# A change to a kernel

A Trainium2 kernel in raw Bass. Each change is traced through the code before it is run; then its result is given, and at the end why.

## The inputs

From the reference program:

~~~python
D_MODEL = 1024
BATCH = 1
SEQ = 512
DEPTH = 2
N_MIXERS = 2
HEAD_DIM = 64
A_Q_HEADS = 12
A_KV_HEADS = 4
A_GROUP = A_Q_HEADS // A_KV_HEADS
WINDOW = 128
BLOCK = 128
SPAN = BLOCK + 2 * WINDOW
B_HEADS = 12
GRID_W = 64
NB_ROWS_MAX = 8
NB_COLS = 16
MEM_HEADS = 4
MEM_LEN = 256
N_BUCKETS = 32
MAX_DISTANCE = 128
D_FF = -(-8 * D_MODEL // (3 * 256)) * 256
RMS_EPS = 1e-6
A_IN = (A_Q_HEADS + 2 * A_KV_HEADS + MEM_HEADS) * HEAD_DIM
B_IN = (3 * B_HEADS + MEM_HEADS) * HEAD_DIM
MIX_WIDTH = (A_Q_HEADS + MEM_HEADS) * HEAD_DIM
NEG = -1e30
DEPTH_2 = 1
CHUNK = 64
RWKV_HEAD_DIM = 64
RWKV_WIDTH = D_MODEL
RWKV_HEADS = RWKV_WIDTH // RWKV_HEAD_DIM
CONV_WIDTH = D_MODEL
CONV_KERNEL = 31
DECAY_LORA = D_MODEL // 16
A_LORA = D_MODEL // 16
V_LORA = D_MODEL // 32
G_LORA = D_MODEL // 8
D_FF_2 = -(-8 * D_MODEL // (3 * 256)) * 256
N_IN_COLS = 3 * RWKV_WIDTH + 2 * CONV_WIDTH + 2 * D_MODEL
LN_EPS = 1e-5
GN_EPS = 64e-5
_drawn_inputs = setup_inputs
def setup_inputs(seed=0):
    out = dict(first_inputs(seed))
    for name, value in second_inputs(seed + 1).items():
        if name != "x":
            out[name + "_2"] = value
    return out
def setup_inputs(seed=0):
    import zlib
    import numpy as np
    out = dict(_drawn_inputs(seed))
    spreads = {}
    factors = {'sink_a': 8.0,
     'post_ffn_norm_2': 3.04,
     'decay_w1_2': 3.373,
     'decay_w2_2': 3.676,
     'gn_w_2': 4.063,
     'gn_b_2': 48.262,
     'conv_b_2': 8.0,
     'conv_ln_b_2': 36.916,
     'conv_ln_w_2': 5.798}
    for name, (base, spread) in spreads.items():
        noise = np.random.default_rng([zlib.crc32(name.encode()), seed]).standard_normal(out[name].shape)
        drawn = base * np.exp(spread * noise) if base else spread * noise
        out[name] = __import__('jax').numpy.asarray(drawn.astype(out[name].dtype))
    for name, factor in factors.items():
        out[name] = (out[name] * factor).astype(out[name].dtype)
    return out
~~~

## The kernel

This version passes the check below. Parts that the changes do not touch are left out, as marked.

~~~python
import numpy as np
import concourse.bass as bass
from concourse import mybir
from contextlib import ExitStack
P = 128
D = 1024
KD = D // P
TOK = 512
NT = TOK // P
HD = 64
HEADS = 12
MEM = 256
# ... lines 13 to 86 left out
def build(nc, t, out, scratch):
# ... lines 88 to 91 left out
    with ctx:
# ... lines 93 to 96 left out
        sg = Signals()
# ... lines 98 to 174 left out
        u_r, u_k, u_v, u_w, u_kk, u_b = (at(f"u_{n}", [P, KD, TOK], big + i * unit)
# ... lines 176 to 198 left out
        ps = ctx.enter_context(nc.psum_tensor("ps", [P, 8, 512], f32))
# ... lines 200 to 261 left out
        for which in RKV_ORDER:
            dense(l, wr, D * which, KD)
        dense(linear("z", 8), wr, 5120, 16)
        dense(linear("conv_out", 9), t["w_conv_out_2"][0], 0, KD)
# ... lines 266 to 268 left out
        L = {}
        panels = []
        g = 0
        for l in linears:
# ... lines 273 to 276 left out
            l.p1 = len(panels)
            L[l.name] = l
        last_reader = {}
        for l in linears:
            if l.version is not None:
                last_reader[l.version] = l.p1
        used, hi_done, lo_done = sg["panel_used"], sg["w_hi_ready"], sg["w_lo_ready"]
# ... lines 284 to 286 left out
        def units(layer):
            lst = []
            for tile in range(8):
                for e in range(2):
                    for blk in range(NT):
# ... lines 292 to 300 left out
                        elif layer == 0:
                            head = 2 * tile + e
                            par, i = (head // 3) % 2, (head // 6) * 3 + head % 3
                            b = 64 * par
                            lo_k, hi_k = max(0, blk - 1), min(NT, blk + 2)
                            u["from"] = (par, qT[:, i, :])
# ... lines 307 to 358 left out
        def parts(kind, half, i, bank):
# ... lines 360 to 363 left out
            if kind in ("tri", "lv"):
                return [(wk[{"lv": "xx"}.get(kind, kind)][:, hs, :], src)]
# ... lines 366 to 368 left out
                        for cb in range(2) for e in range(2)]
            name, other = {"v": ("uv", 1), "b_tok": ("bk", 0), "k_tok": ("bk", 1)}[kind]
            return [(wk[name][side(cb ^ other), cb, hs, :], src[side(cb)]) for cb in range(2)]
        bank_out = [sg[f"bank_out{i}"] for i in range(8)]
        def half_out(eng, kind, i, half):
            m = product_at[(kind, i)]
            eng.wait_ge(bank_out[2 * (m % 4) + half], m // 4 + 1)
        def product_out(eng, kind, i):
            half_out(eng, kind, i, 0)
            half_out(eng, kind, i, 1)
        vec_loads = []
        i = 0
        while i < len(VECS):
            name = VECS[i]
            cnt = VECS.count(name)
            if name == "r_k_2":
                rows = t[name][0].rearrange("(c e) n -> c (e n)", e=2)
            else:
                a = t[name] if len(t[name].shape) == 2 else t[name][0]
                rows = a.rearrange("v (c p) -> (v c) p", p=P)
            r0, done = i * KD, 0
            while done < cnt * KD:
                m = min(cnt * KD - done, P - (r0 + done) % P)
                vec_loads.append((vec_rows[(r0 + done) % P:(r0 + done) % P + m, (r0 + done) // P, :],
                                  rows[done:done + m, :]))
                done += m
            i += cnt
        taps_rows = t["conv_dw_2"][0].rearrange("v (c p) -> (v c) p", p=P)
        vec_loads.append((vec_rows[:, 2, :], taps_rows[0:P, :]))
        vec_loads.append((vec_rows[0:TAPS * KD - P, 3, :], taps_rows[P:TAPS * KD, :]))
        tmp_flat = [at(f"tmpf{i}", [P, TOK], x_off + 2112 * i)[:, :] for i in range(10)]
# ... lines 400 to 409 stand in the diff
            inv = tmp_flat[2 * (c % 2) + 1]
            r, kk = (u[:, c, :].rearrange("p (n t) -> p n t", t=C) for u in (u_r, u_kk))
            nc.vector.tensor_tensor(r, r, d[:, :, 1:C + 1], ALU.mult)
            dve.wait_ge(sg["b_ready"], c + 1)
            nc.vector.scalar_tensor_tensor(kk, kk, -1.0, d[:, :, 0:C], ALU.mult, ALU.mult)
            nc.vector.tensor_tensor(u_k[:, c, :], u_k[:, c, :], inv, ALU.mult).then_inc(sg["k_tilde"], 1)
        @block.sync
        def _(sp):
            rp = scratch["rpb_rows"]
            n_rpb = rp.shape[1]
            window = HEADS * 8 * 31
            for p, pan in enumerate(panels):
                if p >= 4:
                    sp.wait_ge(lo_done, p - 3)
                if p == L["mk1"].p0:
                    sp.wait_ge(sg["tvec_ready"], 1)
                    sp.dma_start(scratch["tvec"], tvec_s[:, None, :].broadcast_to([HEADS, 16, 512])
                                 ).then_inc(sg["tvec_out"], 16)
                if p == L["q0"].p0 + 4:
                    sp.wait_ge(sg["tvec_out"], 16)
                    sp.wait_ge(hl, 24)
                    tv = scratch["tvec"]
                    for b in range(8):
                        sp.dma_start(bias_a[b:P:8, :, :],
                                     bass.AP(tv.tensor, tv.offset + 127 - b, [[504, 16], [512 * 16, HEADS], [1, SPAN_A]])
                                     ).then_inc(sg["bias_a_ready"], 16)
                r = p - L["gu0"].p0 - 6
                if r == 0:
                    sp.dma_start(bass.AP(rp.tensor, rp.offset, [[n_rpb, 16], [window + 16, 9], [1, 16]]),
                                 bass.AP(t["rpb"].tensor, t["rpb"].offset, [[0, 16], [0, 9], [1, 16]])
                                 ).then_inc(sg["rpb_copied"], 16)
# ... lines 441 to 447 left out
                if r == 0:
                    sp.wait_ge(used, L["down0"].p1)
# ... lines 450 to 470 left out
        def _(pool):
            nxt = [0]
            def split_lo(upto):
                while nxt[0] < min(upto, len(panels)):
                    p = nxt[0]
                    pan = panels[p]
                    if pan.scale is not None:
                        pool.wait_ge(loaded[p % 4], loaded_at[p])
                        for k in range(KD):
                            for half in range(2):
                                mu = vec("mu_wag_2", k, half if pan.scale == "wa" else 2)
                                r = raw[:, p % 4, k, 64 * half:64 * half + 64]
                                last = nc.gpsimd.tensor_scalar(r, r, mu, None, ALU.mult)
                        last.then_inc(sg["raw_scaled"], 1)
                    pool.wait_ge(hi_done, p + 1)
                    if p >= 2:
                        pool.wait_ge(used, p - 1)
# ... lines 488 to 490 left out
            for n in ("mk0", "mv0", "mk1", "mv1", "q0", "k0", "v0"):
                split_lo(L[n].p1)
            split_lo(L["qm0"].p1 + 2)
            def attention(layer):
# ... lines 495 to 502 left out
                def widen(tile):
                    for e in range(2):
                        b, src = ul[8 * tile + 4 * e]["from"]
                        ins = nc.gpsimd.tensor_scalar(q_wide[:, e, tile, :], src, head_ones[:, 64 * b:64 * b + 1], None, ALU.mult)
                    ins.then_inc(sg["q_wide_ready"], 1)
                pool.wait_ge(used, last_reader[2 if layer == 0 else 5])
# ... lines 509 to 513 left out
                    put_sink(i)
            added = [0]
            def add_residual(name, src):
                split_lo(L[name].p1 + 2)
                for c in range(KD):
                    added[0] += 1
                    pool.wait_ge(sg["post_scaled"], added[0])
                    nc.gpsimd.tensor_tensor(x_res[:, c, :], x_res[:, c, :], src[:, c, :], ALU.add
                                            ).then_inc(sg["x_new"], 1)
            pool.wait_ge(sg["sink_loaded"], 16)
            attention(0)
            add_residual("out0", mix_out)
            split_lo(L["gu0"].p1)
            add_residual("down0", h_out)
            split_lo(L["qm1"].p1 + 2)
            attention(1)
            add_residual("out1", mix_out)
            split_lo(L["gu1"].p1)
            add_residual("down1", h_out)
            split_lo(lora.p0 + 2)
            pool.wait_ge(sg["x_new"], 8 * 5)
            pool.dma_start(scratch["x"], x_res[:, :, :]).then_inc(sg["x_out"], 16)
            pool.dma_start(wa2[0:64, :], t["decay_w2_2"][0]).then_inc(sg["w2a2_loaded"], 16)
            pool.dma_start(wa2[64:128, :], t["a_2_2"][0]).then_inc(sg["w2a2_loaded"], 16)
            split_lo(lora.p1)
            pool.wait_ge(sg["x_out"], 16)
            pool.dma_start(starts[:, :], t["chunk_starts"]).then_inc(sg["starts_loaded"], 16)
            for n in ("conv_in", "rkv"):
                split_lo(L[n].p1)
            split_lo(L["z"].p0 + 1)
            def b_of(c):
                pool.wait_ge(sg["rk_ready"], c + 1)
# ... lines 546 to 552 stand in the diff
                                        ).then_inc(sg["b_tilde"], 1)
            for i in range(3 * KD):
                split_lo(L["z"].p0 + i + 2)
                freed(pool, L["z"].g0 + i)
                dst = scratch["z"][i] if i < 2 * KD else scratch["conv"][i - 2 * KD]
                pool.dma_start(dst, z_t[i % 2]).then_inc(sg[f"z_out{i % 2}"], 16)
                p = i - KS - 4
                if 0 <= p < NP:
                    for c in (2 * p, 2 * p + 1):
                        b_of(c)
                    for c in (2 * p, 2 * p + 1):
                        bonus_of(c)
# ... lines 565 to 576 stand in the diff
                for half in range(2):
                    half_out(pool, "labT", j, half)
                    for cb in range(2):
                        w = wk["lab_eye"][side(cb), half::2, C * cb:C * cb + C]
                        ins = nc.gpsimd.tensor_tensor(w, w, masks[side(cb), M_EYE:M_EYE + 1, :].broadcast_to([64, 8, C]), ALU.add)
                    ins.then_inc(sg["lab_eye"], 1)
                pool.wait_ge(sg["lab_eye"], 2 * j + 2)
                for half in range(2):
                    for cb in range(2):
                        b = (side(cb), slice(8 * half, 8 * half + 8), slice(C * cb, C * cb + C))
                        ins = nc.gpsimd.tensor_tensor(wk["triT"][b], wk["lab_eye"][b],
                                                      masks[side(cb), M_UP:M_UP + 1, :].broadcast_to([64, 8, C]), ALU.mult)
                    ins.then_inc(sg["triT_first"], 1)
            product_out(pool, "ys", NC - 1)
            for c in range(KD):
                pool.dma_start(u_v[:, c, :], scratch["bonus"][c]).then_inc(sg["bonus_in"], 16)
            for par in range(2):
                pool.wait_ge(sg[f"z_out{par}"], 16 * 3 * KD // 2)
            for c in range(KD):
                pool.dma_start(u_kk[:, c, :], scratch["z"][c]).then_inc(sg["merge_in"], 16)
                pool.dma_start(u_w[:, c, :], scratch["z"][KD + c]).then_inc(sg["merge_in"], 16)
                pool.dma_start(u_b[:, c, :], scratch["conv"][c]).then_inc(sg["merge_in"], 16)
            pool.dma_start(x_res[:, :, :], scratch["x"]).then_inc(sg["x_in_again"], 16)
            for c in range(KD):
                split_lo(L["rwkv_out"].p0 + c + 2)
                pool.wait_ge(sg["z_sig"], 2 * (c + 1))
                nc.gpsimd.tensor_tensor(u_b[:, c, :], u_b[:, c, :], u_w[:, c, :], ALU.mult).then_inc(sg["conv_gated"], 1)
            split_lo(L["rwkv_out"].p1)
            split_lo(L["out2"].p1)
            pool.wait_ge(sg["x_in_again"], 16)
            add_residual("out2", u_r)
            split_lo(L["gu2"].p1)
            add_residual("down2", h_out)
        @block.scalar
        def _(act):
# ... lines 612 to 618 left out
            def split_hi(upto):
                while nxt[0] < min(upto, len(panels)):
# ... lines 621 to 626 left out
                    if p >= 2:
                        act.wait_ge(used, p - 1)
# ... lines 629 to 631 left out
            def groups(name):
                l = L[name]
                for i in range(l.groups):
                    last = l.p0 + (i + 1) * l.per_group
                    split_hi(last + 1)
                    act.wait_ge(used, last)
# ... lines 638 to 665 left out
            def prenorm(version, x_count, gain):
                squares(x_res, pre_sq, sg["x_new"], x_count)
                std()
                act.wait_ge(used, last_reader[version - 1])
                high(version, h_sq, gain)
            def prenorm_late(version, x_count, gain, name):
                act.wait_ge(used, last_reader[version - 1])
# ... lines 673 to 699 left out
            def attention(layer):
# ... lines 701 to 721 left out
                act.wait_ge(used, last_reader[2 if layer == 0 else 5])
# ... lines 723 to 779 left out
            act.wait_ge(used, last_reader[0])
# ... lines 781 to 821 left out
            for i, b in groups("rkv"):
                which, c = RKV_ORDER[i // KD], i % KD
                nc.scalar.activation((u_r, u_k, u_v)[which][:, c, :], ps[:, b, :], ACT.Copy,
                                     scale=omu[:, which, c:c + 1]).then_inc(sg["rkv_own_part"], 1)
            def silu_of(c):
                act.wait_ge(sg["conv_scaled"], c + 1)
                nc.scalar.activation(u_w[:, c, :], u_kk[:, c, :], ACT.Silu, scale=vec("conv_ln_w_2", c),
                                     bias=vec("conv_ln_b_2", c)).then_inc(sg["t_ready"], 1)
            def a_of(c):
                act.wait_ge(sg["pre_a"], c + 1)
                nc.scalar.activation(u_b[:, c, :], ps[:, 7, :], ACT.Sigmoid, bias=vec("a_0_2", c)
                                     ).then_inc(sg["a_ready"], 1)
            def kk_of(c):
                act.wait_ge(sg["t_ready"], KD * 4 + c + 1)
                nc.scalar.activation(u_kk[:, c, :], u_k[:, c, :], ACT.Copy, scale=vec("k_k_2", c))
                if c >= 4:
                    act.wait_ge(sg["kk_sums"], c // 2 - 1)
                nc.scalar.activation(tmp_flat[c % 4], u_k[:, c, :], ACT.Square, scale=vec("k_k_2", c)
                                     ).then_inc(sg["kk_sq"], 1)
            def kk_norm_of(p):
                act.wait_ge(sg["kk_sums"], p + 1)
                if p >= 2:
                    act.wait_ge(sg["kk_rec"], p - 1)
                nc.scalar.activation(head_stat[:, p % 2, 0, :], ps[:, 4, 0:16], ACT.Sqrt).then_inc(sg["kk_norm"], 1)
            def w_of(c):
                act.wait_ge(sg["pre_w"], c + 1)
                act.wait_ge(hl, KD * 9 + c + 1)
                nc.scalar.activation(u_w[:, c, :], ps[:, 4 + c % 3, :], ACT.Sigmoid,
                                     bias=vec("decay_w0_2", c)).then_inc(sg["w_sig"], 1)
            def decay_of(c):
                act.wait_ge(sg["cum_ready"], c + 1)
                if c >= 2:
                    act.wait_ge(sg["k_tilde"], c - 1)
                    act.wait_ge(sg["b_tilde"], c - 1)
                cum = u_w[:, c, :].rearrange("p (n t) -> p n t", t=C)
                nc.scalar.activation(tmp[2 * (c % 2)][:, :, 1:C + 1], cum, ACT.Exp, scale=-DECAY).then_inc(sg["decay"], 1)
                nc.scalar.activation(tmp_flat[2 * (c % 2) + 1], u_w[:, c, :], ACT.Exp, scale=DECAY).then_inc(sg["decay"], 1)
                nc.scalar.activation(decay_end[:, c, :], cum[:, :, C - 1], ACT.Exp, scale=-DECAY).then_inc(sg["decay"], 1)
            def staged(i, b):
                if i >= 2:
# ... lines 862 to 878 stand in the diff
                    kk_of(2 * (i - KS) + 1)
                if 0 <= i - KS - 1 < NP:
                    kk_norm_of(i - KS - 1)
                if i == min(EXP_SLOTS):
                    act.wait_ge(sg["temps_free"], 1)
                for c in W_SLOTS.get(i, ()):
                    w_of(c)
                for c in EXP_SLOTS.get(i, ()):
                    decay_of(c)
            act.wait_ge(sg["x_out"], 16)
            for i, b in groups("z"):
                staged(i, b)
                beside(i)
            act.wait_ge(used, last_reader[8])
            high(9, u_w)
# ... lines 894 to 901 stand in the diff
                if kind not in ("v", "b_tok", "k_tok", "tri", "triT", "lv", "u", "ys"):
                    continue
                act.wait_ge(sg["product_done"], 2 * m + 2)
                bank = 2 * (m % 4) + 1
                if kind == "ys":
                    nc.scalar.activation(u_r[:, :, i * C:(i + 1) * C], ps[:, bank, :].rearrange("p (c n) -> p c n", n=C),
                                         ACT.Copy).then_inc(bank_out[bank], 1)
                    continue
                for dst, src in parts(kind, 1, i, bank):
                    ins = nc.scalar.activation(dst, src, ACT.Copy)
                ins.then_inc(bank_out[bank], 1)
            for c in range(KD + 3):
                if c < KD:
                    act.wait_ge(sg["y_centered"], c + 1)
                    nc.scalar.activation(u_k[:, c, :], u_r[:, c, :], ACT.Square).then_inc(sg["y_sq"], 1)
                if c >= 2 and c < KD + 2:
                    act.wait_ge(sg["y_sq_sums"], c - 1)
                    if c >= 4:
                        act.wait_ge(sg["y_rec"], c - 3)
                    nc.scalar.activation(head_stat[:, c % 2, 0, 0:8], ps[:, (6, 2)[c % 2], 0:8], ACT.Sqrt,
                                         scale=1.0 / HD, bias=eps[:, 2:3]).then_inc(sg["y_std"], 1)
            act.wait_ge(sg["merge_in"], 16 * 3 * KD)
            for c in range(KD):
                act.wait_ge(sg["t_ready"], n["t"] + c + 1)
                nc.scalar.activation(h_hi[:, c, :], u_r[:, c, :], ACT.Copy).then_inc(hh, 1)
                for gate in (u_kk, u_w):
                    nc.scalar.activation(gate[:, c, :], gate[:, c, :], ACT.Sigmoid).then_inc(sg["z_sig"], 1)
            n["t"] += KD
            for i, b in groups("rwkv_out"):
                pass
            act.wait_ge(used, last_reader[10])
# ... lines 933 to 941 left out
        def _(dve):
# ... lines 943 to 964 left out
            def low(version, src, gain=None, width=TOK):
                for c in range(KD):
                    dve.wait_ge(hh, KD * version + c + 1)
                    a, hi, lo = src[:, c, 0:width], h_hi[:, c, 0:width].bitcast(f32), h_lo[:, c, 0:width]
                    if gain:
                        nc.vector.scalar_tensor_tensor(lo, a, gain(c), hi, ALU.mult, ALU.subtract).then_inc(hl, 1)
                    else:
                        nc.vector.tensor_tensor(lo, a, hi, ALU.subtract).then_inc(hl, 1)
            def low_of_chunk(version, src, gain, c):
                dve.wait_ge(hh, KD * version + c + 1)
                nc.vector.scalar_tensor_tensor(h_lo[:, c, :], src[:, c, :], gain(c), h_hi[:, c, :].bitcast(f32),
                                               ALU.mult, ALU.subtract).then_inc(hl, 1)
            def residual(post, late=None):
# ... lines 978 to 982 left out
                for c in range(KD + 3):
                    if post and c < KD:
                        freed(dve, L[name].g0 + c)
                        nc.vector.scalar_tensor_tensor(src[:, c, :], src[:, c, :], gain(c), ps[:, 5, :],
                                                       ALU.mult, ALU.mult).then_inc(sg["post_scaled"], 1)
                    if c >= 3 and late:
                        low_of_chunk(late[0], x_res, late[1], c - 3)
            def prenorm(post, version, gain, permuted=False):
# ... lines 991 to 993 left out
                for c in range(KD + 1):
                    if c < KD:
# ... lines 996 to 999 left out
                        nc.vector.tensor_tensor(o, a, b, ALU.mult).then_inc(sg["t_ready"], 1)
                    if c >= 1:
                        low_of_chunk(version, h_sq, gain, c - 1)
            def ffn(post, version, gain, tag):
# ... lines 1004 to 1007 left out
                n["copies"] = n.get("copies", 0) + 1
# ... lines 1009 to 1014 left out
                for f in range(KF):
                    g = l.g0 + 2 * f
                    dve.wait_ge(used, l.p0 + 2 * f + 1)
                    nc.vector.tensor_tensor(silu[:, f % 2, :], ps[:, g % 4, :], spread_s[:, :], ALU.mult
# ... lines 1019 to 1022 left out
                    dve.wait_ge(used, l.p0 + 2 * f + 2)
                    nc.vector.tensor_tensor(hid[:, f % 2, :], ps[:, (g + 1) % 4, :], spread_s[:, :], ALU.mult
# ... lines 1025 to 1027 left out
                    nc.vector.tensor_tensor(hid[:, f % 2, :], hid[:, f % 2, :], silu[:, f % 2, :], ALU.mult
# ... lines 1029 to 1031 left out
            def attention(layer):
# ... lines 1033 to 1035 left out
                def normalise(tile):
# ... lines 1037 to 1039 left out
                    nc.vector.tensor_tensor(tok_out[:, k, :, :], ps[:, 6 + k, :].rearrange("p (u d) -> p u d", d=HD),
                                            row_sum[:, k, :].unsqueeze(2).broadcast_to([P, 8, HD]), ALU.mult
# ... lines 1042 to 1083 left out
            for c in range(KD):
                nc.vector.tensor_tensor(mem_t[:, c, :], memT[:, c, :], ps[:, 5, 0:MEM], ALU.mult
                                        ).then_inc(sg["t_ready"], 1)
            low(0, mem_t, lambda c: vec("norm_mem", c, 0), MEM)
# ... lines 1088 to 1093 left out
            for i in range(3):
                v = (V0["mu_rkv_2"] + i) * KD
                nc.vector.tensor_scalar(omu[:, i, :], vecs[:, v:v + KD], -1.0, 1.0, ALU.mult, ALU.add)
            v = V0["k_a_2"] * KD
            nc.vector.tensor_scalar(omu[:, 3, :], vecs[:, v:v + KD], -1.0, 1.0, ALU.mult, ALU.add
                                    ).then_inc(sg["omu_ready"], 1)
            low(1, mem_t, lambda c: vec("norm_mem", c, 1), MEM)
# ... lines 1101 to 1117 left out
            for i in range(2):
                g = L["lora"].g0 + 2 * i
                dve.wait_ge(used, L["lora"].p0 + 2 * i + 2)
# ... lines 1121 to 1128 left out
            def conv(count):
                for _ in range(count):
                    k = taken[0]
                    if k >= len(conv_steps):
                        return
                    c, s = conv_steps[k]
                    acc = ps[:, 6 + c % 2, :]
                    if s == 0:
                        freed(dve, L["conv_in"].g0 + 2 * c + 1)
                        if c >= 2:
                            dve.wait_ge(sg["conv_step"], k - 1)
                        nc.vector.tensor_scalar(acc, u_w[:, c, :], tap(TAPS - 1, c), vec("conv_b_2", c),
                                                ALU.mult, ALU.add).then_inc(sg["conv_step"], 1)
                    else:
                        dve.wait_ge(sg["conv_step"], k - 1)
                        last = s == TAPS - 1
                        if last:
                            nc.vector.tensor_copy(u_kk[:, c, 0:s], acc[:, 0:s])
                        nc.vector.scalar_tensor_tensor(u_kk[:, c, s:TOK] if last else acc[:, s:TOK], u_w[:, c, 0:TOK - s],
                                                       tap(TAPS - 1 - s, c), acc[:, s:TOK], ALU.mult, ALU.add
                                                       ).then_inc(sg["conv_step"], 1)
                    taken[0] += 1
            for c in range(KD):
                g = L["conv_in"].g0 + 2 * c + 1
                freed(dve, g - 1)
                dve.wait_ge(used, L["conv_in"].p0 + 2 * c + 2)
                nc.vector.tensor_tensor(u_w[:, c, :], ps[:, g % 4, :], gate_t[c % 2], ALU.mult
                                        ).then_inc(bank_free[g % 4], 1)
                if c:
                    conv(14)
            dve.wait_ge(sg["omu_ready"], 1)
            for i in range(3 * KD):
                which, c = RKV_ORDER[i // KD], i % KD
                g = L["rkv"].g0 + i
                u = (u_r, u_k, u_v)[which]
# ... lines 1164 to 1170 stand in the diff
                for c in range(1, KD):
                    ready(c)
                    a = src[:, 0, :] if c == 1 else acc
                    o = u_w[:, 0, :] if c == KD - 1 else acc
                    ins = nc.vector.tensor_tensor(o, src[:, c, :], a, ALU.add)
                    if c < KD - 1:
                        link(ins)
                ins.then_inc(sg["conv_sum"], 1)
            dve.wait_ge(sg["conv_step"], len(conv_steps))
            add_up(u_kk, lambda c: None)
            spread()
            for c in range(KD):
                nc.vector.tensor_tensor(u_kk[:, c, :], u_kk[:, c, :], ps[:, 5, :], ALU.subtract
                                        ).then_inc(sg["conv_centered"], 1)
            add_up(u_w, lambda c: dve.wait_ge(sg["conv_sq"], c + 1))
            rstd()
            spread()
            for c in range(KD):
                nc.vector.tensor_tensor(u_kk[:, c, :], u_kk[:, c, :], ps[:, 5, :], ALU.mult
                                        ).then_inc(sg["conv_scaled"], 1)
            def kk_inverse(p):
                norm, inv = head_stat[:, p % 2, 0, :], head_stat[:, p % 2, 1, :]
                dve.wait_ge(sg["kk_norm"], p + 1)
                link(nc.vector.tensor_scalar(norm, norm, 1e-12, None, ALU.max))
                if p >= 2:
                    dve.wait_ge(sg["kk_spread"], 2 * p - 2)
                nc.vector.reciprocal(inv, norm).then_inc(sg["kk_rec"], 1)
            def kk_and_k(c):
                dve.wait_ge(sg["kk_spread"], c + 1)
# ... lines 1200 to 1206 stand in the diff
                    dve.wait_ge(sg["rk_sums"], c - 1)
                nc.vector.scalar_tensor_tensor(b, u_r[:, c, :], vec("r_k_2", c), u_k[:, c, :], ALU.mult, ALU.mult
# ... lines 1209 to 1221 stand in the diff
                if 0 <= p < NP:
                    kk_and_k(2 * p)
                    kk_and_k(2 * p + 1)
                    bonus_of(2 * p)
                if 0 <= i - KS - 1 < NP:
                    kk_inverse(i - KS - 1)
# ... lines 1228 to 1233 stand in the diff
                    dve.wait_ge(sg["w_sig"], c + 1)
                    nc.vector.tensor_tensor_scan(u_w[:, c, :], starts[:, :], u_w[:, c, :], 0.0, ALU.mult, ALU.add
# ... lines 1236 to 1245 stand in the diff
            dve.wait_ge(sg["cleared"], 2)
            def heads(bank, r):
                return ps[r, bank, :].rearrange("p (h n) -> p h n", n=C)
            def mask(i, r):
                return masks[r, i:i + 1, :].broadcast_to([r.stop - r.start, 8, C])
            for m, (kind, i) in enumerate(products):
                banks = (2 * (m % 4), 2 * (m % 4) + 1)
                for half in range(2):
                    hs = slice(8 * half, 8 * half + 8)
                    if half == 1 and kind not in ("labT", "lakT", "mrbT", "mrkT", "tri_first", "z", "x"):
                        continue
                    dve.wait_ge(sg["product_done"], 2 * m + half + 1)
                    bank = banks[half]
                    if kind in ("labT", "lakT", "mrbT", "mrkT"):
                        for cb in range(2):
                            block = cb if kind in ("labT", "mrbT") else 1 - cb
                            r = side(block)
                            if kind == "labT":
                                dst = wk["lab_eye"][r, half::2, C * cb:C * cb + C]
                            else:
                                dst = wk["lak" if kind == "lakT" else "mrbk"][r, cb, half::2, :]
                            mk = M_STRICT if kind in ("labT", "lakT") else M_INCL
                            ins = nc.vector.tensor_tensor(dst, heads(bank, r), mask(mk, r), ALU.mult)
                    elif kind in ("tri_first", "z"):
                        mk, dst = (M_LOW, wk["tri"]) if kind == "tri_first" else (M_LOW + i[1], wk["z"])
                        ins = nc.vector.tensor_tensor(dst[:, hs, :], heads(bank, slice(0, P)), mask(mk, slice(0, P)), ALU.mult)
                    elif kind == "x":
                        if half == 0:
                            product_out(dve, "lv", i // 2)
                        r = side(i % 2)
                        ins = nc.vector.tensor_tensor(wk["xx"][r, hs, :], heads(bank, r), wk["xx"][r, hs, :], ALU.add)
                    elif kind == "ys":
                        for e in range(2):
                            s = state[side(e), :, HD * e:HD * e + HD]
                            link(nc.vector.tensor_tensor(s, s, heads(bank, side(e)), ALU.add))
                            ins = nc.vector.tensor_tensor(s, s, decay_end[side(e), :, i:i + 1].broadcast_to([64, KD, C]),
                                                          ALU.mult)
# ... lines 1283 to 1287 left out
            for c in range(KD + 4):
                if c < KD:
                    dve.wait_ge(sg["y_sums"], c + 1)
                    nc.vector.scalar_tensor_tensor(u_r[:, c, :], ps[:, 4 + c % 2, :], -1.0 / HD, u_r[:, c, :], ALU.mult,
# ... lines 1292 to 1298 left out
                if c >= 4:
# ... lines 1300 to 1302 left out
                    nc.vector.scalar_tensor_tensor(y, y, vec("gn_w_2", k), ps[:, (3, 7)[k % 2], :], ALU.mult, ALU.mult
# ... lines 1304 to 1307 left out
                    link(nc.vector.scalar_tensor_tensor(y, u_v[:, k, :], vec("gn_b_2", k), y, ALU.add, ALU.add))
                    dve.wait_ge(sg["gate_done"], k + 1)
                    nc.vector.tensor_tensor(y, y, ps[:, k % 2, :], ALU.mult).then_inc(sg["t_ready"], 1)
            low(10, u_r)
            for c in range(KD):
                g = L["rwkv_out"].g0 + c
                dve.wait_ge(used, L["rwkv_out"].p0 + c + 1)
                dve.wait_ge(sg["z_sig"], 2 * c + 1)
                nc.vector.tensor_tensor(u_kk[:, c, :], ps[:, g % 4, :], u_kk[:, c, :], ALU.mult
# ... lines 1317 to 1320 left out
            low(11, u_kk)
# ... lines 1322 to 1327 left out
        def _(pe):
# ... lines 1329 to 1367 left out
            def project(name, width=TOK, between=None, sums=None):
                l = L[name]
                for i in range(l.groups):
# ... lines 1371 to 1373 left out
                    for q in range(l.per_group):
# ... lines 1375 to 1379 left out
                        for k in range(pan.kc):
# ... lines 1381 to 1395 left out
                            if sums is not None and i == 0:
                                if end:
                                    last.then_inc(used, 1)
# ... lines 1399 to 1402 left out
                        else:
                            last.then_inc(used, 1)
# ... lines 1405 to 1516 left out
            prenorm()
            project("q0")
            project("k0")
            values("v0")
            project("qm0")
            attention(0)
            project("out0")
            residual(mix_sq)
            ffn("0")
            prenorm()
            project("q1")
            project("k1")
            values("v1")
            project("qm1")
            attention(1)
            project("out1")
            residual(mix_sq)
            ffn("1")
            prenorm()
            project("lora")
            project("conv_in")
            project("rkv")
            def conv_sums(count):
                pe.wait_ge(sg["conv_sum"], count)
                chunk_sums(u_w[:, 0, :], True, True)
            def pre_a(c):
                if c == 0:
                    pe.wait_ge(sg["w2a2_loaded"], 16 * 2)
                    pe.wait_ge(sg["lora_ready"], 2)
                else:
                    pe.wait_ge(sg["a_ready"], c)
                nc.tensor.matmul(ps[:, 7, :], wa2[64:128, c * P:(c + 1) * P], lora_wa[64:128, :], start=True, stop=True
# ... lines 1549 to 1555 stand in the diff
                                 ).then_inc(sg["pre_w"], 1)
            def kk_sums(p):
                pe.wait_ge(sg["kk_sq"], 2 * p + 2)
                if p:
                    pe.wait_ge(sg["kk_norm"], p)
                for e in range(2):
                    for j in range(NT):
                        last = nc.tensor.matmul(ps[:, 4, 8 * e + 2 * j:8 * e + 2 * j + 2],
                                                tmp_flat[(2 * p + e) % 4][:, j * P:(j + 1) * P], head_ones[:, 0:P:HD],
                                                start=True, stop=True)
                last.then_inc(sg["kk_sums"], 1)
            def kk_spread(c):
                if c == 0:
# ... lines 1569 to 1575 stand in the diff
                        last = nc.tensor.matmul(ps[side(e), 5 + c % 2, j * P:(j + 1) * P],
                                                head_stat[:, c // 2 % 2, 1, k:k + 1].broadcast_to([P, HD]),
                                                ident[:, :], start=True, stop=True)
                last.then_inc(sg["kk_spread"], 1)
            def rk_sums(c):
                if c == 0:
                    pe.wait_ge(sg["a_ready"], KD)
                pe.wait_ge(sg["rk_ready"], c + 1)
                if c:
                    pe.wait_ge(sg["bonus_v"], c)
# ... lines 1586 to 1600 stand in the diff
                    rk_sums(2 * p)
                if 0 <= i - KS - 1 < NP:
                    kk_sums(i - KS - 1)
                if 0 <= i - KS - 2 < NP:
                    kk_spread(2 * (i - KS - 2))
                    kk_spread(2 * (i - KS - 2) + 1)
                if 0 <= p < NP:
                    rk_sums(2 * p + 1)
                for c in W_SLOTS.get(i, ()):
                    pre_w(c)
            project("z", between={i: (lambda i=i: beside(i)) for i in range(2 * KD)})
            project("conv_out", between={i: (lambda i=i: beside(2 * KD + i)) for i in range(KD)})
            pe.wait_ge(*reader[0])
            pe.wait_ge(sg["w_sig"], KD)
            pe.wait_ge(sg["b_tilde"], KD)
            pe.wait_ge(sg["k_tilde"], KD)
            pe.wait_ge(sg["cleared"], 2)
            all_freed("conv_out")
            for m, (kind, i) in enumerate(products):
                banks = (2 * (m % 4), 2 * (m % 4) + 1)
                for half in range(2):
                    bank = banks[half]
                    if m >= 4:
                        pe.wait_ge(bank_out[bank], m // 4)
                    c_of = range(4 * half, 4 * half + 4)
                    h_of = range(8 * half, 8 * half + 8)
                    if kind in ("v", "b_tok", "k_tok"):
                        src = {"v": u_v, "b_tok": u_b, "k_tok": u_k}[kind]
                        for c in c_of:
                            last = nc.tensor.transpose(ps[:, bank, (c % 4) * P:(c % 4 + 1) * P],
                                                       src[:, c, i * P:(i + 1) * P], ident[:, :])
                    elif kind in ("labT", "lakT", "mrbT", "mrkT"):
# ... lines 1633 to 1765 left out
def kernel(**inputs):
# ... lines 1767 to 1782 left out
    scratch = {}
    for name, shape in (("tvec", (HEADS, 16, 512)), ("rpb_rows", (16, 8 * (HEADS * 8 * 31 + 16) + 16)), ("x", (P, KD, TOK)), ("z", (2 * KD, P, TOK)),
                        ("conv", (KD, P, TOK)), ("bonus", (KD, P, TOK))):
        scratch[name] = nc.dram_tensor("scratch_" + name, shape, f32, kind="Internal").ap()
    out = nc.dram_tensor("out", (1, TOK, D), f32, kind="ExternalOutput").ap()
    build(nc, t, out, scratch)
    r = run_bass_kernel_spmd(nc, [arrays], core_ids=[0])
    return r.results[0]["out"]
~~~

## The check

Each version is built for the chip and then run in the instruction-level simulator with its race detector on. The run must end, and the outputs must be finite and agree with the reference within bounds. A version can fail by a data race, a semaphore race, a deadlock, NaN or inf, wrong values, a read of memory that it has not written, or a refusal by the build. The simulator fills memory that was never written with NaN and refuses most reads of bytes that still belong to an earlier tile. The race detector takes semaphore waits and drains, with what follows from them, as order. Queue order serves between TensorE's matmuls and transposes, except in the row-tile case below; on another engine it does not order a compute instruction's write after an earlier compute instruction's read, whatever the distance. It also counts as data races, when nothing orders them, two engines on one PSUM bank and 32-partition quadrant, reads included; two matmuls from different row tiles of one tiling mode into one bank and quadrant; and two Pool instructions in which different Q7 cores both read or both write the same 16 partitions, the cores being counted from each operand's start partition. A wait on an engine's compute instruction covers its earlier compute instructions. Most reads of SBUF or PSUM bytes last written under another tensor's name are refused, padding included.

## Change 1, to the kernel above

~~~diff
--- before.py
+++ after.py
@@ -400,10 +400,11 @@
         out_s = at("out_s", [P, NT, D], big)
         conv_steps = [(c, s) for c0 in range(0, KD, 2) for s in range(TAPS) for c in (c0, c0 + 1)]
         T_GATE = KD * 5
-        KS = 10
+        LN = 0
+        KS = LN + 8
         NP = KD // 2
-        W_SLOTS = {17: (0, 1, 2), 18: (3, 4, 5), 19: (6, 7)}
-        EXP_SLOTS = {19: (0, 1), 20: (2, 3), 21: (4, 5), 22: (6, 7)}
+        W_SLOTS = {16: (0, 1, 2), 17: (3, 4, 5), 18: (6, 7)}
+        EXP_SLOTS = {18: (0, 1), 19: (2, 3), 20: (4, 5), 21: (6, 7)}
         def scale_by_decay(dve, c):
             dve.wait_ge(sg["decay"], 3 * (c + 1))
             d = tmp[2 * (c % 2)]
@@ -546,7 +547,7 @@
                 nc.gpsimd.tensor_tensor(u_b[:, c, :], u_b[:, c, :], u_kk[:, c, :], ALU.mult).then_inc(sg["b_ready"], 1)
             def bonus_of(c):
                 pool.wait_ge(sg["bonus_v"], c + 1)
-                pool.dma_start(scratch["bonus"][c], tmp_flat[4 + c % 2]).then_inc(sg[f"bonus_out{c % 2}"], 16)
+                pool.dma_start(scratch["bonus"][c], tmp_flat[4 + c % 4]).then_inc(sg[f"bonus_out{c % 4}"], 16)
             def b_tilde_of(c):
                 pool.wait_ge(sg["decay"], 3 * (c + 1))
                 nc.gpsimd.tensor_tensor(u_b[:, c, :], u_b[:, c, :], tmp_flat[2 * (c % 2) + 1], ALU.mult
@@ -565,12 +566,13 @@
                 for c in EXP_SLOTS.get(i - 1, ()):
                     b_tilde_of(c)
             split_lo(L["rwkv_out"].p0 + 2)
-            for par in range(2):
-                pool.wait_ge(sg[f"bonus_out{par}"], 16 * KD // 2)
+            for q in range(4):
+                pool.wait_ge(sg[f"bonus_out{q}"], 16 * KD // 4)
             pool.wait_ge(sg["w_sig"], KD)
             pool.wait_ge(sg["b_tilde"], KD)
             pool.wait_ge(sg["k_tilde"], KD)
             pool.dma_start(g2[:, :], t["g_2_2"][0]).then_inc(sg["g2_loaded"], 16)
+            pool.wait_ge(used, L["conv_out"].p1)
             nc.gpsimd.memset(wk["lab_eye"][:, :, :], 0.0)
             nc.gpsimd.memset(wk["triT"][:, :, :], 0.0).then_inc(sg["cleared"], 1)
             for j in range(NC // 2):
@@ -862,17 +864,17 @@
                     act.wait_ge(sg[f"z_out{i % 2}"], 16 * (i // 2))
                 nc.scalar.activation(z_t[i % 2], ps[:, b, :], ACT.Copy).then_inc(bank_free[b], 1)
             def beside(i):
-                if i == 2:
+                if i == LN:
                     mean()
-                if i == 5:
+                if i == LN + 3:
                     for c in range(KD):
                         act.wait_ge(sg["conv_centered"], c + 1)
                         nc.scalar.activation(u_w[:, c, :], u_kk[:, c, :], ACT.Square).then_inc(sg["conv_sq"], 1)
-                if 3 <= i < 3 + KD:
-                    a_of(i - 3)
-                if i == 6:
+                if LN + 1 <= i < LN + 1 + KD:
+                    a_of(i - LN - 1)
+                if i == LN + 4:
                     std(1)
-                for c in {8: range(3), 9: range(3, KD)}.get(i, ()):
+                for c in {LN + 6: range(3), LN + 7: range(3, KD)}.get(i, ()):
                     silu_of(c)
                 if 0 <= i - KS < NP:
                     kk_of(2 * (i - KS))
@@ -894,8 +896,8 @@
             for i, b in groups("conv_out"):
                 staged(2 * KD + i, b)
                 beside(2 * KD + i)
-            for par in range(2):
-                act.wait_ge(sg[f"bonus_out{par}"], 16 * KD // 2)
+            for q in range(4):
+                act.wait_ge(sg[f"bonus_out{q}"], 16 * KD // 4)
             act.wait_ge(sg["x_out"], 16)
             act.wait_ge(sg["cleared"], 2)
             for m, (kind, i) in enumerate(products):
@@ -1164,7 +1166,7 @@
                 dve.wait_ge(sg["rkv_own_part"], i + 1)
                 nc.vector.scalar_tensor_tensor(u[:, c, 1:TOK], ps[:, g % 4, 0:TOK - 1], vec("mu_rkv_2", c, which),
                                                u[:, c, 1:TOK], ALU.mult, ALU.add).then_inc(bank_free[g % 4], 1)
-                conv(6)
+                conv(7)
             conv(len(conv_steps))
             def add_up(src, ready):
                 acc = ps[:, 6, :]
@@ -1200,7 +1202,8 @@
                 nc.vector.tensor_tensor(u_kk[:, c, :], u_kk[:, c, :], ps[:, 5 + c % 2, :], ALU.mult
                                         ).then_inc(sg["kk_ready"], 1)
                 dve.wait_ge(sg["a_ready"], c + 1)
-                a, b = tmp_flat[6 + c % 2], tmp_flat[8 + c % 2]
+                a, b = ps[:, 5 + c % 2, :], tmp_flat[8 + c % 2]
+                dve.wait_ge(sg["kk_ready"], c + 1)
                 link(nc.vector.tensor_scalar(a, u_b[:, c, :], vec("k_a_2", c), omu[:, 3, c:c + 1], ALU.mult, ALU.add))
                 link(nc.vector.tensor_tensor(u_k[:, c, :], u_k[:, c, :], a, ALU.mult))
                 if c >= 2:
@@ -1209,13 +1212,11 @@
                                                ).then_inc(sg["rk_ready"], 1)
             def bonus_of(c):
                 dve.wait_ge(sg["rk_sums"], c + 1)
-                if c >= 2:
-                    dve.wait_ge(sg[f"bonus_out{c % 2}"], 16 * (c // 2))
-                nc.vector.tensor_tensor(tmp_flat[4 + c % 2], u_v[:, c, :], ps[:, 7, :], ALU.mult).then_inc(sg["bonus_v"], 1)
+                if c >= 4:
+                    dve.wait_ge(sg[f"bonus_out{c % 4}"], 16 * (c // 4))
+                nc.vector.tensor_tensor(tmp_flat[4 + c % 4], u_v[:, c, :], ps[:, 7, :], ALU.mult).then_inc(sg["bonus_v"], 1)
             dve.wait_ge(sg["x_out"], 16)
             for i in range(KS + 1, KS + 8):
-                if i == 2 * KD:
-                    low(9, u_w)
                 if 0 <= i - KS - 4 < NP:
                     bonus_of(2 * (i - KS - 4) + 1)
                 p = i - KS - 3
@@ -1228,6 +1229,7 @@
             for i in (0, 2):
                 ins = nc.vector.memset(tmp[i][:, :, 0:1], 1.0)
             ins.then_inc(sg["temps_free"], 1)
+            low(9, u_w)
             dve.wait_ge(sg["starts_loaded"], 16)
             for c in range(KD + 2):
                 if c < KD:
@@ -1236,10 +1238,11 @@
                                                  ).then_inc(sg["cum_ready"], 1)
                 if c >= 2:
                     scale_by_decay(dve, c - 2)
-            for par in range(2):
-                dve.wait_ge(sg[f"bonus_out{par}"], 16 * KD // 2)
+            for q in range(4):
+                dve.wait_ge(sg[f"bonus_out{q}"], 16 * KD // 4)
             dve.wait_ge(sg["x_out"], 16)
             dve.wait_ge(sg["b_tilde"], KD)
+            dve.wait_ge(used, L["conv_out"].p1)
             nc.vector.memset(wk["lak"][:, :, :, :], 0.0)
             nc.vector.memset(wk["uv"][:, :, :, :], 0.0)
             nc.vector.memset(state[:, :, :], 0.0).then_inc(sg["cleared"], 1)
@@ -1549,7 +1552,7 @@
                                  ).then_inc(sg["pre_a"], 1)
             def pre_w(c):
                 if c == 0:
-                    pe.wait_ge(sg["kk_ready"], KD)
+                    pe.wait_ge(sg["rk_ready"], KD)
                 if c >= 3:
                     pe.wait_ge(sg["w_sig"], c - 2)
                 nc.tensor.matmul(ps[:, 4 + c % 3, :], wa2[0:64, c * P:(c + 1) * P], lora_wa[0:64, :], start=True, stop=True
@@ -1569,7 +1572,7 @@
                     pe.wait_ge(sg["conv_scaled"], KD)
                 pe.wait_ge(sg["kk_rec"], c // 2 + 1)
                 if c >= 2:
-                    pe.wait_ge(sg["kk_ready"], c - 1)
+                    pe.wait_ge(sg["rk_ready"], c - 1)
                 for j in range(NT):
                     for e in range(2):
                         k = 8 * (c % 2) + 2 * j + e
@@ -1586,15 +1589,15 @@
                 nc.tensor.matmul(ps[:, 7, :], head_ones[:, :], tmp_flat[8 + c % 2], start=True, stop=True
                                  ).then_inc(sg["rk_sums"], 1)
             def beside(i):
-                if i == 2:
+                if i == LN:
                     conv_sums(1)
-                if i == 3:
+                if i == LN + 1:
                     token_spread("conv_centered", KD)
-                if 3 <= i < 3 + KD:
-                    pre_a(i - 3)
-                if i == 6:
+                if LN + 1 <= i < LN + 1 + KD:
+                    pre_a(i - LN - 1)
+                if i == LN + 4:
                     conv_sums(2)
-                if i == 7:
+                if i == LN + 5:
                     token_spread("conv_scaled", KD)
                 p = i - KS - 3
                 if 0 <= p < NP:
~~~

### Trace

1. Hunks in order:
   - Constants: `LN = 0`, `KS = 8`, W slots 16–18, EXP slots 18–21.
   - Pool `bonus_of`: `tmp_flat[4 + c % 4]`, semaphores `bonus_out0..3`.
   - Pool drain: four waits of 16*8//4 = 32, plus `used >= L["conv_out"].p1` before the `lab_eye` and `triT` memsets.
   - Act `beside`: mean 0, squares 3, a_of 1–8, std 4, silu 6 and 7. Act drain: four waits.
   - DVE: `conv(7)`; `a` moves from `tmp_flat[6..7]` to PSUM banks 5/6 with a `kk_ready` wait; bonus ring of four; `low(9, u_w)` moves after `temps_free`; four drains; a `used` wait before the `lak` memset.
   - PE: `pre_w(0)` and `kk_spread(c >= 2)` wait on `rk_ready` instead of `kk_ready`; early slots follow `LN`.

2. `conv(7)`. `conv_steps` has 8*31 = 248 entries. The `conv_in` loop takes 7*14 = 98, leaving 150; 24*7 = 168 exceeds that. `if k >= len(conv_steps): return` stops it. Every `u_w[:, c, :]` exists before the rkv loop. At s = 0 with c >= 2, the last step of c-2 is index k-2, and `conv_step >= k - 1` covers it. The faster pace is harmless.

3. Can LN = 0 block PE before z group 0? `conv_sums(1)` waits `conv_sum` 1. DVE gives it after rkv and the conv steps, which need rkv groups and `rkv_own_part`, not z. Act does the mean in slot 0, and PE's spread is in slot 1. Squares in Act slot 3 feed PE `conv_sums(2)` in slot 4; Act std in slot 4 feeds the PE spread in slot 5; silu runs in 6 and 7. Each Act group i follows PE group i, and each of these steps has its supplier in the same or an earlier slot.

4. `pre_a(0)` in slot 1 writes bank 7, which held odd-channel conv accumulators. PE has already waited for `conv_sum` 1, and that DVE instruction follows all conv steps. `add_up` uses bank 6. `pre_a(c)` waits `a_ready` c, so the single bank is handed over each time. `a_of(7)` lands in slot 8; `rk_sums(0)` in slot 11 waits `a_ready` KD.

5. The new PSUM operand: `a = ps[:, 5 + c % 2, :]`. VectorE may write fp32 into PSUM, and each instruction has at most one PSUM tensor input (`u_k` and `u_b` are in SBUF), which the Trainium skill's PSUM page allows. Write after read: `u_kk * ps[5 + c % 2]` increments `kk_ready`, then `dve.wait_ge(sg["kk_ready"], c + 1)` precedes the write. The write and the multiply by `a` are both wrapped in `link`; its body is left out, but it already guarded this same pair. No suspicion remains on DVE itself.

6. Does PE overwrite `a`? `kk_spread(2)` writes bank 5, last used by `kk_and_k(0)`. It waits `rk_ready >= 1`, and the `rk_ready` instruction follows both uses of `a`. `kk_spread(3)` waits 2, and c = 7 waits 6, for `kk_and_k(5)`. `kk_spread(0)` and (1) come after `conv_scaled` KD, so the last reads of banks 5 and 6 are done. `pre_w(0..2)` uses banks 4, 5, 6 after `rk_ready` 8. Bank 4's last reader, `kk_norm(3)`, precedes `kk_rec` 4, on which PE waited.

7. Does the longer wait make a cycle?
   - PE slot 11: `rk_sums(0)` (rk_ready 1), `kk_sums(2)`, `kk_spread(2)` (rk_ready 1), `kk_spread(3)` (rk_ready 2), `rk_sums(1)`. DVE at i = 11 does `kk_and_k(0)` and `kk_and_k(1)`, needing `kk_spread` 1 and 2 from slot 10; `kk_rec` 2 came at DVE i = 10.
   - Slot 12: `kk_spread(5)` needs rk_ready 4. `kk_and_k(3)` needs `rk_sums` 2, from slot 11. DVE's `bonus_of(1)` before it also needs `rk_sums` 2.
   - Slot 13: `kk_spread(7)` needs rk_ready 6, so `kk_and_k(5)` with `rk_sums` 4 from slot 12. No cycle.

8. Bonus ring. DVE `bonus_of(4)` at i = 13 waits `bonus_out0 >= 16`. Pool issues bonus 0 at i = 12 (`p = i - KS - 4`), after z group 12 is freed. PE finished group 12 before `beside(13)`, where `rk_sums(5)` needs `bonus_v` 5. Pool at 12 also needs `bonus_v` 2, given by DVE at the head of i = 12. `bonus_of(6)` waits `bonus_out2` 16, from Pool i = 13, while PE needs it in `beside(14)`. This closes too. Each semaphore has one DMA in flight and totals 32, matching the three drains. Buffers 6 and 7 are no longer `a`; `b` keeps 8 and 9.

9. `low(9, u_w)`. The loop now covers i = 9..15, so the old `i == 2*KD` never occurs. DVE reaches the moved call after `bonus_of(7)`, which needs `rk_sums` 8 (PE slot 14) and `bonus_out3` 16 (Pool 13). Act issues `high(9)` after z, before conv_out, and `low` waits `hh`. In Act slot 16, `w_of(c)` waits `hl >= 72 + c + 1` before overwriting `u_w[c]`. PE's `pre_w(0..2)` itself waits only for rk_ready 8. No circle arises, and both reads of the old `u_w` are ordered.

10. W and EXP slots. `pre_w(3..5)` in slot 17 needs w_sig 1..3 from Act 16; `pre_w(6..7)` needs 4, 5 from Act 17. Act 18 runs `w_of(6)`, `w_of(7)`, waits `temps_free`, then decays 0 and 1 with cum_ready 1 and 2. `decay_of(2)` in Act 19 needs `b_tilde` 1: Pool does it at i = 19 through `EXP_SLOTS.get(i - 1)`, after Act's `staged(19)`, which precedes `beside(19)`. It needs `k_tilde` 1, from DVE `scale_by_decay(0)` after scan 2. The last, decays 6 and 7 in slot 21, need `b_tilde` 5 and 6 from Pool 21. The `temps_free` memsets follow `kk_norm` 4, hence `kk_sums` 4, so PE's reads of buffers 0 and 2 are over.

11. `b_tilde` KD now arrives at Pool i = 22, so it no longer implies that conv_out group 23 is done. The `lak` memset could have overrun operands still read by PE. `dve.wait_ge(used, L["conv_out"].p1)` restores that order, and Pool has its own. PE's final conv_out groups need nothing from those memsets. Addresses of `wk` are left out, as is the naming in `Signals` of `bonus_out2` and `bonus_out3`; the printed on-demand f-string names suggest no separate list.

12. Weighing: no printed path gives a cycle or an unordered pair. The riskiest new access is DVE writing `a` into banks 5/6 between PE spreads; `pe.wait_ge(sg["rk_ready"], c - 1)` closes it, with the `kk_ready` wait for the same-engine overwrite. The forecast is that the version passes, with small doubt for hidden aliases and semaphore users.

Verdict before the run: it passes the check (chance of passing: 87 in 100).

### Result

The version passed the check.

## Why change 1 passed

A near version failed with a data race:

~~~text
RaceCondition: Single-core race (core 0)
WRITE(wk_lak_115) without proper synchronization with prior op READ(h_lo_75) which is PE instruction #7356, but this WRITE is only synchronized with PE instructions through #7353.
Prior Instruction I-18347 :  PE Matmult out=[dt.float32@ps_set+1536:[[4096, 128], [1, 512]]] in=[dt.float32r@h_lo_75_set:[[4096, 128], [1, 512]], dt.float32r@w_hi1_71_set:[[1024, 128], [1, 128]]] start_tensor_calc=False stop_tensor_calc=False tile_size=(128, 128) tile_position=(0, 0) 
Current Instruction I-8087 : DVE Memset wait:S[b_tilde]>=8 out=[dt.float32@wk_lak_115_set:[[2048, 128], [1, 2048]]] mode=Const constant=0 
~~~

From that version to this one:

~~~diff
--- before.py
+++ after.py
@@ -573,4 +573,5 @@
             pool.wait_ge(sg["k_tilde"], KD)
             pool.dma_start(g2[:, :], t["g_2_2"][0]).then_inc(sg["g2_loaded"], 16)
+            pool.wait_ge(used, L["conv_out"].p1)
             nc.gpsimd.memset(wk["lab_eye"][:, :, :], 0.0)
             nc.gpsimd.memset(wk["triT"][:, :, :], 0.0).then_inc(sg["cleared"], 1)
@@ -1242,4 +1243,5 @@
             dve.wait_ge(sg["x_out"], 16)
             dve.wait_ge(sg["b_tilde"], KD)
+            dve.wait_ge(used, L["conv_out"].p1)
             nc.vector.memset(wk["lak"][:, :, :, :], 0.0)
             nc.vector.memset(wk["uv"][:, :, :, :], 0.0)
~~~

The easiest place to break is the start of the scratch clears.

The message shows that `wk_lak_115` overlaps `h_lo_75`, which a TensorE matmul still reads. The order used to come indirectly. The last EXP slot was 22, so Pool ran the final `b_tilde_of` at i = 23, after `freed(pool, L["z"].g0 + i)` for the last conv_out group. The body of `freed` is not printed; by its use it waits until that group's bank has been copied out.

Change 1 moves the last slot to 21. `b_tilde` 8 then comes at Pool i = 22 and says nothing about group 23. The near version's memset carried `S[b_tilde]>=8` and was ordered only through PE #7353, while PE #7356 still read `h_lo`.

In this version `dve.wait_ge(used, L["conv_out"].p1)` makes the clear wait for every conv_out panel. Pool has the same wait before clearing `lab_eye` and `triT`; a failure of the Pool wait alone is not run.

The deciding rule is in the message: a write must be synchronized with an earlier read on another engine. The skill agrees that engines are ordered only through semaphores. The simulator pass does not show how a chip would behave.

The trace in hindsight. Step 11 decided it: "it no longer implies that conv_out group 23 is done", closed by DVE's `used` wait. One detail of step 10 is false: it puts Act's `temps_free` wait in slot 18 after `w_of(6)` and `w_of(7)`, while in the code `if i == min(EXP_SLOTS)` comes before the `W_SLOTS` loop. This changes nothing, since the `temps_free` memsets wait for neither call. Step 12 ranks the bank 5/6 write as the riskiest access, while the near run failed at the memset step 11 describes.

Steps 5, 8 and 11 lean on left-out lines: the body of `link`, the place of `between` relative to a group, `freed`, and the `wk` addresses. Step 11's remark on `bonus_out2` and `bonus_out3` naming is a guess. The pass settles those doubts for the simulator, and the message confirms that `lak` overlaps `h_lo`.

To carry over. When a pipeline's slots are moved earlier, list every later wait that ordered buffer reuse only through the old slot position, and check that the write into each reused buffer still waits on its last reader's own semaphore, as `used` does here, or on a signal that follows that reader.
